# Two transformer-like blocks with attention, SSM, gMLP and conformer branches

A Trainium2 kernel in Tile, and a series of changes to it. Each change is traced through the code, then its result is given.

The kernel carries 1024 tokens of width 1024 through two blocks of gated branches, mostly holding activations feature-major as 128-partition pages of 1024 columns. `linear` loads weight columns, splits them into high and low F32R parts, and accumulates three matmuls per 128-row slice of the contraction (`mm3`) into a PSUM tile, which a callback such as `ev_z` evicts through the scalar and vector engines. Head projections go to DRAM tensors such as `self.fd` and are loaded again head by head. Generators such as `norms`, `unit_norm` and `mix` are advanced by those callbacks, so their instructions sit between the matmul groups. Recorded accesses to each tile order the engines, and each tag's `bufs` count limits how many of its tiles are live at once.

## The inputs

The reference program's inputs, by name, type and shape:

~~~text
x: float32 [1, 1024, 1024]
c: float32 [1, 1024]
w_mod: float32 [1, 1024, 6144]
b_mod: float32 [1, 6144]
norm1_g: float32 [1, 1024]
w_in: float32 [1, 1024, 3524]
ssm_a_re: float32 [1, 32, 64]
ssm_a_im: float32 [1, 32, 64]
ssm_log_dt: float32 [1, 32]
ssm_b_re: float32 [1, 32, 64, 16]
ssm_b_im: float32 [1, 32, 64, 16]
ssm_c_re: float32 [1, 32, 16, 64]
ssm_c_im: float32 [1, 32, 16, 64]
ssm_d: float32 [1, 512]
w_ssm_glu: float32 [1, 512, 2048]
b_ssm_glu: float32 [1, 2048]
kv_norm_g: float32 [1, 128]
idx_k_norm_g: float32 [1, 64]
w_uk: float32 [1, 128, 8, 64]
w_uv: float32 [1, 128, 8, 64]
w_attn_proj: float32 [1, 512, 1024]
w_out: float32 [1, 1024, 1024]
norm2_g: float32 [1, 1024]
w_ffn_gate: float32 [1, 1024, 2816]
w_ffn_up: float32 [1, 1024, 2816]
w_ffn_down: float32 [1, 2816, 1024]
final_g: float32 [1024]
norm_g_2: float32 [1, 1024]
w_in_2: float32 [1, 1024, 8200]
b_gate_2: float32 [1, 3072]
conv_w_2: float32 [1, 31, 512]
conv_b_2: float32 [1, 512]
conv_norm_g_2: float32 [1, 512]
conv_norm_b_2: float32 [1, 512]
w_a_2: float32 [1, 512, 1024]
gmlp_norm_g_2: float32 [1, 512]
w_s_2: float32 [1, 4, 128, 128]
b_s_2: float32 [1, 4, 128]
w_b_2: float32 [1, 512, 1024]
q_norm_g_2: float32 [1, 64]
k_norm_g_2: float32 [1, 64]
b_f_2: float32 [1, 8]
w_c_2: float32 [1, 512, 1024]
w_out_2: float32 [1, 1024, 1024]
~~~

## The kernel

This version passes the check below. Parts that the changes do not touch are left out, as marked.

~~~python
import math
from contextlib import ExitStack
import concourse.bass as bass
import concourse.tile as tile
from concourse import mybir
from concourse._compat import with_exitstack
F32 = mybir.dt.float32
F32R = mybir.dt.float32r
BF = mybir.dt.bfloat16
I32 = mybir.dt.int32
AF = mybir.ActivationFunctionType
OP = mybir.AluOpType
PSUM = bass.MemoryType.PSUM
DRAM = bass.MemoryType.DRAM
T = 1024
D = 1024
EPS = 1e-6
BIG = 1e30
NEG = -3.0e38
def f32(ap):
    return ap.bitcast(F32)
def pieces(n):
    if n <= 512:
        return [(0, n)]
    if n == 640:
        return [(0, 384), (384, 256)]
    return [(0, 512), (512, n - 512)]
def flat(x):
    return x.rearrange("p a b -> p (a b)")
def blocks(x, c=128):
    return x.rearrange("p (b c) -> p b c", c=c)
class Arena:
    def __init__(self, core, tag):
        self.core, self.tag, self.page, self.used, self.n = core, tag, None, T, 0
# ... lines 35 to 50 left out
class Core:
    def __init__(self, ctx, tc, I, out, dbg=None):
        self.tc, self.nc, self.I, self.out, self.dbg = tc, tc.nc, I, out, dbg
        self.sb = ctx.enter_context(tc.tile_pool(name="sb", bufs=1))
        self.ps = ctx.enter_context(tc.tile_pool(name="ps", bufs=1, space=PSUM))
        self.dr = ctx.enter_context(tc.tile_pool(name="dr", bufs=1, space=DRAM))
# ... lines 57 to 61 left out
    def pg(self, tag, dt=F32, bufs=1):
        return self.sb.tile([128, T], dt, name=tag, tag=tag, bufs=bufs)
    def sides(self, tag, n, dt=F32R):
        out = []
        for _ in range(2):
            ps = [blocks(self.pg(tag, dt, bufs=n), 512) for _ in range(n // 2)]
            out.append([ps[k // 2][:, k % 2] for k in range(n)])
        return out
    @staticmethod
    def cut(pages):
        return [[p[:, h * 512:h * 512 + 512] for p in pages] for h in range(2)]
    def pl(self):
        return self.ps.tile([128, 2, 512], F32, name="pl", tag="pl", bufs=2)
    def p1(self):
        return self.ps.tile([128, 512], F32, name="p1", tag="p1", bufs=4)
    def dram(self, shape, tag):
        return self.dr.tile(shape, F32, name=tag, tag=tag, bufs=1)
    def show(self, name, ap):
        if self.dbg is not None:
            self.dbg(name, ap)
    def ts(self, out, a, s1, s2=None, op0=OP.mult, op1=None, accum=None, eng=None):
        kw = {}
        if op1 is not None:
            kw["op1"] = op1
        if accum is not None:
            kw["accum_out"] = accum
        return (eng or self.nc.vector).tensor_scalar(out=out, in0=a, scalar1=s1, scalar2=s2, op0=op0, **kw)
    def tt(self, out, a, b, op, eng=None):
        return (eng or self.nc.vector).tensor_tensor(out=out, in0=a, in1=b, op=op)
    def stt(self, out, a, s, b, op0, op1):
        return self.nc.vector.scalar_tensor_tensor(out=out, in0=a, scalar=s, in1=b, op0=op0, op1=op1)
    def act(self, out, a, f=AF.Identity, bias=0.0, scale=1.0, accum=None):
        plain = isinstance(bias, float) and bias == 0.0 and isinstance(scale, float) and scale == 1.0
        if f == AF.Identity and plain and accum is None:
            return self.nc.scalar.copy(out, a)
        kw = {} if accum is None else {"accum_out": accum}
        return self.nc.scalar.activation(out, a, f, bias=bias, scale=scale, **kw)
    def load(self, out, src, after=None):
        i = self.nc.sync.dma_start(out, src)
        if after is not None:
            self.later(i, after)
        return i
    def later(self, inst, ref):
        self.tc.add_manual_dep(self.ins(inst), self.ins(ref).name,
                               mybir.DependencyInfo(mybir.DependencyClass.NoSync, mybir.DependencyReason.DATA),
                               reason="keeps memory free")
    @staticmethod
    def ins(i):
        return getattr(i, "ins", i)
    def split(self, hi, lo, src, scale=1.0, eng=None):
        self.act(hi, src, scale=scale)
        if scale == 1.0:
            return self.tt(lo, src, f32(hi), OP.subtract, eng)
        else:
            return self.stt(lo, src, scale, f32(hi), OP.mult, OP.subtract)
    def mm(self, out, a, b, start=True, stop=True):
        self.tick = self.nc.tensor.matmul(out, a, b, start=start, stop=stop, skip_group_check=True)
    def mm3(self, out, ah, al, bh, bl, start=True, stop=True):
        self.mm(out, ah, bh, start, False)
        self.mm(out, ah, bl, False, False)
        self.mm(out, al, bh, False, stop)
    def tp(self, out, a, n=128):
        return self.nc.tensor.transpose(out, a, self.ident[:n, :n])
    def wraw(self, w, r0, kt, c0, n):
        out = []
        for k in range(0, kt, 4):
            m = min(4, kt - k)
            raw = self.pg("wr", bufs=4).rearrange("p (k n) -> p k n", n=256)
            self.load(raw[:, :m, :n],
                      w[r0 + k * 128:r0 + (k + m) * 128, c0:c0 + n].rearrange("(k p) n -> p k n", p=128), self.wmark)
            out.append((k, m, raw))
        return out
    def wsplit(self, raw, kt, o, n):
        wh = blocks(self.pg("wh", F32R, bufs=2))
        wl = blocks(self.pg("wl", F32R, bufs=2))
        for k, m, r in raw:
            self.last_split = self.split(wh[:, k:k + m, :n], wl[:, k:k + m, :n], r[:, :m, o:o + n], eng=self.weng)
        return wh, wl
    def linear(self, w, cols, kt, xh, xl, evict, r0=0, half=None):
        groups, i = [], 0
        while i < len(cols):
            c0, n = cols[i]
            if i + 1 < len(cols) and n == 128 and cols[i + 1][0] == c0 + 128:
                groups.append([(i, 0, 128), (i + 1, 128, cols[i + 1][1])])
                i += 2
            else:
                groups.append([(i, 0, n)])
                i += 1
        for g in groups:
            raw = self.wraw(w, r0, kt, cols[g[0][0]][0], sum(n for _, _, n in g))
            for m, o, n in g:
                wh, wl = self.wsplit(raw, kt, o, n)
                p = self.pl() if half is None else self.p1()
                for h in range(2) if half is None else (half,):
                    o = p[:n, h] if half is None else p[:n]
                    for k in range(kt):
                        self.mm3(o, wh[:, k, :n], wl[:, k, :n], xh[h][k], xl[h][k], k == 0, k == kt - 1)
                    self.beats.append(self.tick)
                tick = self.tick
                evict(m, flat(p) if half is None else p)
                if half is None:
                    self.pace = tick
                    next(self.aside, None)
    def linear_t(self, w, c0, kt, xh, xl, evict):
        ws = []
        for j, (k, m, raw) in enumerate(self.wraw(w, 0, kt, c0, 256)):
            h, l = (self.pg(t, F32R, bufs=4) for t in ("wth", "wtl"))
            self.split(h, l, flat(raw), eng=self.nc.gpsimd if j else None)
            ws += [(blocks(h, 256)[:, i], blocks(l, 256)[:, i]) for i in range(m)]
        for i in range(8):
            if i % 2 == 0:
                p = blocks(self.p1(), 256)
            s = slice(i % 4 * 128, i % 4 * 128 + 128)
            for k in range(kt):
                self.mm3(p[:, i % 2], xh[i // 4][k][:, s], xl[i // 4][k][:, s], *ws[k], k == 0, k == kt - 1)
            if i % 4 == 3:
                self.pace = self.tick
            if i % 2 == 1:
                evict(i // 2, p)
            if i % 4 == 3:
                next(self.aside, None)
    def rsqrt_cols(self, ss, n):
        v = self.small([ss.shape[-1]])
        self.ts(v, ss, 1.0 / n, EPS, OP.mult, OP.add)
        return self.rsqrt(v)
    def rsqrt(self, v):
        w = v.shape[-1]
        r = self.small([w])
        a = self.small([w])
        ri = r.bitcast(I32)
        self.ts(ri, v.bitcast(I32), 1, None, OP.logical_shift_right)
        self.ts(ri, ri, -1.0, float(0x5F3759DF), OP.mult, OP.add)
        for _ in range(3):
# ... lines 195 to 197 left out
        return r
    def col_sums(self, parts, nparts=128, half=None):
        p = self.p1()
        i0, n = (0, 8) if half is None else (4 * half, 4)
        sq = parts[0]
        for more in parts[1:]:
            c = slice(128 * i0, 128 * (i0 + n))
            self.tt(sq[:, c], sq[:, c], more[:, c], OP.add, self.nc.gpsimd)
        for i in range(i0, i0 + n):
            self.mm(p[:, i - i0:i - i0 + 1], sq[:nparts, i * 128:(i + 1) * 128], self.ones[:nparts, 0:1])
        return p[:, 0:n]
    def row_bcast4(self, r):
        d = blocks(self.pg("diag")[:, :512])
        p = self.p1()
        self.act(d, r[:, :, None].to_broadcast([128, 4, 128]))
        for i in range(4):
            self.tp(p[:, i * 128:(i + 1) * 128], d[:, i])
        return p
    def row_bcast(self, r):
        d = self.pg("diag")
        p = self.pl()
        for h in range(2):
            s = slice(h * 512, h * 512 + 512)
            self.act(blocks(d[:, s]), r[:, 4 * h:4 * h + 4, None].to_broadcast([128, 4, 128]))
            for i in range(4):
                self.tp(p[:, h, i * 128:(i + 1) * 128], d[:, s][:, i * 128:(i + 1) * 128])
        return flat(p)
    def consts(self):
        nc = self.nc
        self.ones = self.small([128])
        nc.gpsimd.memset(self.ones, 1.0)
        self.ident = self.small([128])
        nc.gpsimd.memset(self.ident, 1.0)
        nc.gpsimd.affine_select(self.ident, self.ident, [[1, 128]], OP.is_equal, 0.0, base=0, channel_multiplier=-1)
        self.causal = self.small([256], BF)
        nc.gpsimd.memset(self.causal, 0.0)
        nc.gpsimd.affine_select(self.causal[:, 128:], self.causal[:, 128:], [[-1, 128]], OP.is_ge, BIG,
                                base=0, channel_multiplier=1)
    def vectors(self, items, eng=None):
        nc = self.nc
        raw = self.small([128])
        n0, where = 0, {}
        for name, aps in items:
            n = 0
            for c0, ap in aps if isinstance(aps, list) else [(0, aps)]:
                n, w = ap.shape
                (eng or nc.gpsimd).dma_start(raw[n0:n0 + n, c0:c0 + w], ap)
            where[name] = (n0, n)
            n0 += n
        p = self.p1()
        self.tp(p[:, :n0], raw[:n0], n0)
        v = self.small([n0])
        nc.vector.tensor_copy(v, p[:, :n0])
        return {k: v[:, a:a + n] for k, (a, n) in where.items()}
    def params(self):
        I = self.I
        def r(name):
            return I[name].flatten().rearrange("(n p) -> n p", p=128)
# ... lines 256 to 259 left out
    def params1(self):
        I = self.I
        def r(name):
            return I[name].flatten().rearrange("(n p) -> n p", p=128)
        def dup(name):
            a = I[name].flatten().rearrange("(n p) -> n p", n=1)
            return [(0, a), (64, a)]
# ... lines 267 to 269 left out
    def params2(self):
        I = self.I
        def r(name):
            return I[name].flatten().rearrange("(n p) -> n p", p=128)
# ... lines 274 to 276 left out
    def mod_setup(self):
        th = self.small([8])
        self.act(th, self.cond, AF.Tanh, scale=0.5)
        self.ts(th, th, 0.5, 0.5, OP.mult, OP.add)
        self.tt(self.cond, th, self.cond, OP.mult)
        self.mod = {}
    def mod_rows(self, part, k):
        return self.I["w_mod"][0][:, part * 1024:(part + 1) * 1024].rearrange("(p k) n -> p k n", k=8)[:, k]
    def mod_fast(self, part):
        p = self.p1()
        acc = self.pg("macc2", bufs=2)
# ... lines 288 to 323 left out
    def together(*todo):
        todo, done = list(todo), [0.0] * len(todo)
        while todo:
            for j, (steps, n) in reversed(list(enumerate(todo))):
                done[j] += n
                while done[j] >= 1:
                    done[j] -= 1
                    if next(steps, steps) is steps:
                        todo.pop(j), done.pop(j)
                        break
            yield
    def norm1(self):
        xnt = self.sb.tile([128, 8, T], F32, name="xnt", tag="xnt", bufs=1)
        for g in range(4):
            xt = [None, None]
            ss = self.small([2])
            for j in range(2):
                i = 2 * g + j
                x = self.pg("xt", bufs=8)
                xt[j] = x
                self.load(x, self.I["x"][0][i * 128:(i + 1) * 128])
                sq = self.pg("sqj")
                self.act(sq, x, AF.Square, accum=ss[:, j:j + 1])
            r = self.rsqrt_cols(ss, D)
            for j in range(2):
                i = 2 * g + j
                self.ts(xt[j], xt[j], r[:, j:j + 1])
                p = blocks(flat(self.pl()))
                for k in range(8):
                    self.tp(p[:, k], xt[j][:, k * 128:(k + 1) * 128])
                self.act(xnt[:, :, i * 128:(i + 1) * 128], p)
        scale = self.mod_fast(1)
        gs = self.small([8])
        self.stt(gs, scale, 1.0, self.v["norm1_g"], OP.add, OP.mult)
        for k in range(8):
            self.act(xnt[:, k], xnt[:, k], scale=gs[:, k:k + 1])
        shift = self.mod_fast(0)
        self.wmark = self.last_mod
        uh = self.sides("uh", 8)
        ul = self.sides("ul", 8)
        order = []
        for s in range(2):
            for k in range(8):
                u = xnt[:, k, 512 * s:512 * s + 512]
                i = self.act(uh[s][k], u, bias=shift[:, k:k + 1])
                if len(order) >= 2:
                    self.later(i, order[-2])
                order.append(self.stt(ul[s][k], u, shift[:, k:k + 1], f32(uh[s][k]), OP.add, OP.subtract))
        self.show("u", xnt)
        return uh, ul
    def proj1(self, uh, ul):
        nc = self.nc
        w = self.I["w_in"][0]
        ckv = self.pg("ckv")
        def ev_ckv(m, p):
            self.act(ckv, p)
        self.linear(w, [(1024, 128)], 8, uh, ul, ev_ckv)
        qi = [self.pg("qi", F32R, bufs=4) for _ in range(4)]
        def ev_qi(m, p):
            for j in range(2):
                a, b = slice(64 * j, 64 * j + 64), slice(64 - 64 * j, 128 - 64 * j)
                x = qi[2 * m + j]
                self.act(x[a], p[a])
                self.tt(x[b], p[a], f32(x[a]), OP.subtract)
        self.linear(w, [(1152, 128), (1280, 128)], 8, uh, ul, ev_qi)
        self.ssm_params()
        kiw = self.pg("kiw")
        def ev_ki(m, p):
            self.act(kiw[:68], p[:68])
        self.linear(w, [(1408, 68)], 8, uh, ul, ev_ki)
        sq = self.pg("sqn", bufs=2)
        self.act(sq, ckv, AF.Square)
        rc = self.rsqrt_cols(self.col_sums([sq]), 128)
        sq2 = self.pg("sqn", bufs=2)
        self.act(sq2[:64], kiw[:64], AF.Square)
        rk = self.rsqrt_cols(self.col_sums([sq2], 64), 64)
        self.cd = self.dram([128, T], "cd")
        kih = self.pg("kih", F32R)
        kil = self.pg("kil", F32R)
        wi = self.small([8, 4])
        for h in range(2):
            p = self.p1()
            for i in range(4):
                c = h * 512 + i * 128
                self.tp(p[:, i * 68:i * 68 + 68], kiw[:68, c:c + 128], 68)
            self.ts(wi[:, 4 * h:4 * h + 4], blocks(p[:, :272], 68)[:, :, 64:68], 1.0 / 16)
        def norms():
            kin = self.pg("kin")
            for h in range(2):
                c = slice(512 * h, 512 * h + 512)
                rb = self.row_bcast4(rk[:, 4 * h:4 * h + 4])
                self.stt(kin[:64, c], kiw[:64, c], self.v["idx_k_norm_g"][:64], rb[:64], OP.mult, OP.mult)
            self.act(kin[64:128], kin[:64])
            self.split(kih, kil, kin)
            self.show("kin", kin)
            yield
            for h in range(2):
                c = slice(512 * h, 512 * h + 512)
                rb = self.row_bcast4(rc[:, 4 * h:4 * h + 4])
                self.stt(ckv[:, c], ckv[:, c], self.v["kv_norm_g"], rb, OP.mult, OP.mult)
            self.load(self.cd, ckv)
            self.show("ckvn", ckv)
            yield
        norms = norms()
        self.xsd = self.dram([4, 8, 128, 128], "xsd")
        def ev_xs(m, p):
            x = self.pg("gst", bufs=2)
            self.act(x.rearrange("p (t j) -> p t j", t=8), p.rearrange("p (j t) -> p t j", t=8))
            for g in range(8):
                self.load(self.xsd[m, g].rearrange("(t c) j -> c t j", c=16), blocks(x[16 * g:16 * g + 16]))
            if m:
                next(norms, None)
        self.linear(w, [(128 * i, 128) for i in range(4)], 8, uh, ul, ev_xs)
        self.sc = self.index(qi, kih, kil, wi)
        for _ in self.aside:
            pass
        self.aside = self.together((self.ssm(), 1.4))
        self.qd = self.dram([4, 128, T], "qd")
        self.first_q = len(self.beats)
        self.qmarks = []
        def ev_q(m, p):
            x = self.pg("gst", bufs=2)
            self.qmarks.append(self.act(x, p))
            self.load(self.qd[m], x)
        self.linear(w, [(512 + 128 * i, 128) for i in range(4)], 8, uh, ul, ev_q)
        self.tg = self.dram([16, 128, T], "tg")
        def ev_g(m, p):
            g = self.pg("gst", bufs=2)
            self.mark = self.act(g, p, AF.Tanh, scale=0.5)
            self.load(self.tg[m], g)
            self.gates.append(self.mark)
# ... lines 455 to 484 left out
    def topk(self, sc):
# ... lines 486 to 500 left out
        def count(data, bound, op):
            for j, d in enumerate(data):
                self.ts(junk[:, :d.shape[1]], d, bound[:, j:j + 1], 0.0, op, OP.add, accum=cnt[:, j:j + 1])
# ... lines 504 to 510 left out
        H = self.small([6], I32)
# ... lines 512 to 528 left out
        L = self.small([6])
# ... lines 530 to 561 left out
    def to_float(self, f, key, m):
        self.ts(m, key, 31, -1, OP.arith_shift_right, OP.bitwise_xor)
        self.stt(f, m, -2 ** 31, key, OP.bitwise_or, OP.bitwise_xor)
    def cmul(self, o, a, b, t, eng=None):
        self.tt(t, a[1], b[1], OP.mult, eng)
        self.tt(o[0], a[0], b[0], OP.mult, eng)
# ... lines 568 to 571 left out
    def round_to(self, o, x, inv):
        magic = 12582912.0
        self.ts(o, x, inv, magic, OP.mult, OP.add)
        self.ts(o, o, -magic, None, OP.add)
# ... lines 576 to 593 left out
    def ssm_params(self):
        nc, I = self.nc, self.I
        gp = nc.gpsimd
        G = 32
# ... lines 598 to 708 left out
        for h in range(4):
            gs = slice(8 * h, 8 * h + 8)
            E = blocks(self.pg("s_E"))
            F = blocks(self.pg("s_F"))
# ... lines 713 to 723 left out
    def pair(self, tag, bufs=1):
        x = self.pg(tag, bufs=bufs)
        return blocks(x[:, :512]), blocks(x[:, 512:])
    def ssm_weights(self, f):
# ... lines 728 to 730 left out
        b4 = [128, 4, 8, 16]
        def outer(o, t, coefs, vecs, lo):
            o4 = o.rearrange("p g (k c) -> p g k c", c=16)
            t4 = t.rearrange("p g (k c) -> p g k c", c=16)
# ... lines 735 to 744 left out
        R = self.pg("s_R", bufs=2)
        ks = R[:, 768:832]
        R = blocks(R[:, :768], 192)
# ... lines 748 to 763 left out
    def ssm_part(self, f, R, O, Os, Tg):
        nc = self.nc
        gs = slice(4 * f, 4 * f + 4)
        E, F = self.pair("s_EF", 2)
# ... lines 768 to 808 left out
        def tok(x):
            return x.rearrange("p (t j) -> p j t", t=8)
# ... lines 811 to 831 left out
    def glu(self):
# ... lines 833 to 845 left out
        vals = {}
        def ev(m, p):
            i, gate = m // 2, m % 2
            if not gate:
                vals[i] = self.pg("g_val", bufs=2)
                self.act(vals[i], p, bias=b[:, i:i + 1], scale=0.5)
                return
            th = self.pg("g_th", bufs=2)
            tg = self.pg("g_tg", bufs=2)
            self.load(tg, self.tg[i])
            self.mark = self.act(th, p, AF.Tanh, scale=0.25, bias=hb[:, 8 + i:9 + i])
            self.stt(th, th, 1.0, vals[i], OP.add, OP.mult)
            self.ts(tg, tg, 1.0, None, OP.add, eng=self.nc.gpsimd)
            self.tt(th, tg, th, OP.mult, self.nc.gpsimd)
            self.load(self.m1[i], th)
            self.show(f"m1{i}", th)
# ... lines 862 to 865 left out
    def logits(self, hd, i):
# ... lines 867 to 869 left out
        L = self.pg("L", bufs=5)
# ... lines 871 to 886 left out
    def turn(self, hd, i):
# ... lines 888 to 896 left out
        L = hd.pop(("L", i))
# ... lines 898 to 904 left out
    def weigh(self, hd, g):
# ... lines 906 to 911 left out
        self.mark = hd["evict"](g, p)
    def attend(self, heads, aside=iter(())):
        todo = []
        def units():
# ... lines 916 to 942 left out
    def attention1_heads(self):
        nc = self.nc
        I = self.I
# ... lines 946 to 985 left out
        def head(h):
# ... lines 987 to 1000 left out
            self.tt(q[64:], x[64:], f32(q[64:]), OP.subtract, nc.gpsimd)
            def ev(g, p):
                c = slice(g * 256, g * 256 + 256)
                i = self.act(at[t][b, c], p[64:])
                self.tt(at[t][b, c], p[:64], at[t][b, c], OP.add)
                if hh == 1 and not ready:
                    self.atth.append(self.pg("atth", F32R, bufs=4))
                    self.attl.append(self.pg("attl", F32R, bufs=4))
                ready.append(g)
                if hh == 1 and g ^ 1 in ready:
                    c = slice(g // 2 * 512, g // 2 * 512 + 512)
                    self.split(self.atth[t][:, c], self.attl[t][:, c], at[t][:, c], eng=nc.gpsimd)
                return i
            def qk(out, qs, ks, stop):
                self.mm(out, q[:, qs], kh[:, ks], True, False)
                self.mm(out, q[:, qs], kl[:, ks], False, stop)
# ... lines 1017 to 1021 left out
    def merge1(self):
# ... lines 1023 to 1026 left out
        for s in range(2):
            c = slice(512 * s, 512 * s + 512)
            def ev(m, p):
                if m % 2 == 0:
                    tb[s] = self.pg("g_tg", bufs=2)
                    m1[s] = self.pg("g_val", bufs=2)
                    self.load(blocks(tb[s], 512), self.tg[8 + m:10 + m, :, c].rearrange("m p t -> p m t"))
                    self.load(blocks(m1[s], 512), self.m1[m:m + 2, :, c].rearrange("m p t -> p m t"))
                    tb[s], m1[s] = blocks(tb[s], 512), blocks(m1[s], 512)
                th = self.pg("g_th", bufs=2)[:, :512]
                self.stt(th, tb[s][:, m % 2], 1.0, p, OP.add, OP.mult)
                self.stt(th, m1[s][:, m % 2], 0.5, th, OP.mult, OP.add)
                self.split(self.mh[s][m], self.ml[s][m], th)
            self.linear(w, [(128 * i, 128) for i in range(8)], 4, self.cut(self.atth), self.cut(self.attl), ev, half=s)
    def add_squares(self, acc, x, k, scale=1.0, half=None):
        c = slice(0, T) if half is None else slice(512 * half, 512 * half + 512)
        if k < 2:
            if len(acc) <= k:
                acc.append(self.pg("sqa", bufs=4))
            self.act(acc[k][:, c], x[:, c], AF.Square, scale=scale)
            return
        s = self.pg("sqn", bufs=2)
        self.act(s[:, c], x[:, c], AF.Square, scale=scale)
        self.tt(acc[k % 2][:, c], acc[k % 2][:, c], s[:, c], OP.add, self.nc.gpsimd if k % 2 == 0 else None)
    def out1(self):
        I = self.I
# ... lines 1053 to 1072 left out
        for s in range(2):
            c = slice(512 * s, 512 * s + 512)
            def ev(m, p):
                if m % 2 == 0:
                    x = self.pg("xc", bufs=2).rearrange("p (i f) -> p i f", f=256)
                    self.load(x, I["x"][0][c, m * 128:m * 128 + 256].rearrange("(i p) f -> p i f", p=128), self.mark)
                    xs[s] = x
                h = self.h[m]
                q = blocks(self.p1())
                o = m % 2 * 128
                for i in range(4):
                    self.tp(q[:, i], xs[s][:, i, o:o + 128])
                self.act(h[:, c], flat(q))
                self.stt(h[:, c], p, g1[:, m:m + 1], h[:, c], OP.mult, OP.add)
                self.add_squares(acc, h, m, half=s)
                if s == 1 and m in (1, 4):
                    next(norms[0], None)
# ... lines 1090 to 1094 left out
    def ffn(self, uh, ul, norm):
        I = self.I
# ... lines 1097 to 1111 left out
                    def ev_g(m, p):
                        self.act(th[:, m], p, AF.Tanh, scale=0.5)
                        self.stt(th[:, m], th[:, m], 1.0, p, OP.add, OP.mult)
                        next(mods, None)
                    def ev_u(m, p):
                        self.tt(th[:, m], th[:, m], p, OP.mult)
                        self.split(fh[2 * pair + m][:, c], fl[2 * pair + m][:, c], th[:, m])
                        if m == 0:
                            next(norm, None)
# ... lines 1121 to 1131 left out
                def ev_g(m, p):
                    th = self.pg("f_th", bufs=2)
                    self.act(th, p, AF.Tanh, scale=0.5)
                    self.stt(th, th, 1.0, p, OP.add, OP.mult)
                    us[m] = th
                def ev_u(m, p):
                    th = us[m]
                    self.tt(th, th, p, OP.mult)
                    fh.append(self.pg("fh", F32R, bufs=6))
                    fl.append(self.pg("fl", F32R, bufs=6))
                    self.split(fh[-1], fl[-1], th)
                self.linear(wg, [(c0, 128), (c0 + 128, 128)], 8, uh, ul, ev_g)
                self.linear(wu, [(c0, 128), (c0 + 128, 128)], 8, uh, ul, ev_u)
            def ev_d(m, p):
                h = self.h[m]
                self.stt(h, p, g2[:, m:m + 1], h, OP.mult, OP.add)
# ... lines 1148 to 1197 left out
    def fox(self, hh, hl):
# ... lines 1199 to 1206 left out
        def forget(p):
            fp = self.pg("kiw")
            self.act(fp[:8], p[:8])
            yield
            p = self.p1()
            for i in range(8):
                self.tp(p[:, i * 8:i * 8 + 8], fp[:8, i * 128:(i + 1) * 128], 8)
            x, a, e, s, q, lf = (self.small([64]) for _ in range(6))
            self.tt(blocks(x, 8), blocks(p[:, :64], 8), bf[:, None, :].to_broadcast([128, 8, 8]), OP.add)
            self.ts(a, x, -1.0)
            self.tt(a, a, x, OP.min)
            self.act(e, a, AF.Exp)
            self.ts(s, e, 2.0, None, OP.add)
            nc.vector.reciprocal(s, s)
            self.tt(s, s, e, OP.mult)
            self.tt(a, s, s, OP.mult)
            self.ts(q, a, 2.0 / 17)
            for n in (15, 13, 11, 9, 7, 5, 3):
                self.stt(q, q, 2.0 / n, a, OP.add, OP.mult)
            self.stt(q, q, 2.0, s, OP.add, OP.mult)
            self.stt(lf, x, 0.0, q, OP.min, OP.subtract)
            yield
            p = self.pl()
            for i in range(8):
                self.tp(flat(p)[:8, i * 128:(i + 1) * 128], lf[:, i * 8:i * 8 + 8])
            cc = self.pg("kin")
            self.act(fp[:8], flat(p)[:8])
            nc.vector.tensor_tensor_scan(out=cc[:8], data0=fp[:8], data1=self.ones[:8, 0:1].to_broadcast([8, T]),
                                         initial=0.0, op0=OP.add, op1=OP.mult)
            self.load(self.cdram, cc[:8])
            self.show("c", cc[:8])
        pending = []
        def advance():
            for g in list(pending):
                if next(g, self) is self:
                    pending.remove(g)
        def start(g):
            advance()
            pending.append(g)
            next(g)
        self.linear(w, [(8192, 8)], 8, hh, hl, lambda m, p: start(forget(p)))
        gq = self.small([1])
        self.ts(gq, self.v["q_norm_g_2"], -0.125)
        self.fd = self.dram([4, 4, 2, 128, T], "fd")
        def unit_norm(g, j, gain, x, ss):
            r = self.rsqrt_cols(ss, 64)
            for i in range(2):
                y = blocks(x[i], 64)
                self.tt(y, y, r[:, 16 * i:16 * i + 16, None].to_broadcast([128, 16, 64]), OP.mult, nc.gpsimd)
            yield
            yield
            yield
            for f in range(2):
                hi = self.pg("xsh", F32R, bufs=2)
                lo = self.pg("xsl", F32R, bufs=2)
                for s in range(2):
                    q = self.p1()
                    for i in range(4):
                        o = 256 * i + 128 * f
                        self.tp(q[:, i * 128:(i + 1) * 128], x[s][:, o:o + 128])
                    cs = slice(512 * s, 512 * s + 512)
                    self.act(hi[:, cs], q, scale=gain)
                    self.stt(lo[:, cs], q, gain, f32(hi[:, cs]), OP.mult, OP.subtract)
                    yield
                for i, y in enumerate((hi, lo)):
                    self.load(self.fd[2 * g + f, j, i], f32(y))
        for j, (c0, gain) in enumerate(((6656, self.v["k_norm_g_2"]), (6144, gq))):
            for g in range(2):
                x = []
                ss = self.small([32])
                def ev(i, p):
                    advance()
                    if i % 2 == 0:
                        x.append(self.pg("xraw", bufs=5))
                    y = x[-1][:, 512 * (i % 2):512 * (i % 2) + 512]
                    self.act(y, flat(p))
                    sq = self.pg("sqk", bufs=2)[:, :512]
                    self.act(sq, y, AF.Square)
                    nc.vector.tensor_reduce(out=ss[:, 8 * i:8 * i + 8], in_=blocks(sq, 64), op=OP.add, axis=mybir.AxisListType.X)
                self.linear_t(w, c0 + 256 * g, 8, hh, hl, ev)
                start(unit_norm(g, j, gain, x, ss))
        for g in range(2):
            def ev_v(i, p):
                advance()
                if i % 2 == 0:
                    self.vst = self.pg("xsh", F32R, bufs=2), self.pg("xsl", F32R, bufs=2)
                hi, lo = (y[:, 512 * (i % 2):512 * (i % 2) + 512] for y in self.vst)
                self.split(hi, lo, flat(p))
                if i % 2 == 1:
                    for y, part in enumerate(self.vst):
                        for f in range(2):
                            self.load(blocks(self.fd[2 * g + f, 2, y])[:, 2 * i - 2:2 * i + 2],
                                      f32(blocks(part, 256)[:, :, 128 * f:128 * f + 128]))
            self.linear_t(w, 7168 + 256 * g, 8, hh, hl, ev_v)
        def ev_z(m, p):
            advance()
            sz = self.pg("xraw", bufs=5)
            self.act(sz, p, AF.Tanh, scale=0.5)
            self.stt(sz, sz, 1.0, p, OP.add, OP.mult)
            self.ts(sz, sz, 0.5, eng=nc.gpsimd)
            self.load(self.fd[m, 3, 0], sz)
        self.linear(w, [(7680 + 128 * t, 128) for t in range(4)], 8, hh, hl, ev_z)
    def fox_heads(self):
        nc = self.nc
        parts = {}
        self.xh, self.xl = [], []
        def head(h):
            t, hd = h // 2, h % 2
            b = slice(64 * hd, 64 * hd + 64)
            if hd == 0:
                vs = []
                for i in range(2):
                    v = self.pg("fvs", bufs=4)
                    for j in range(2):
                        self.load(blocks(v)[:, :, 64 * j:64 * j + 64],
                                  blocks(self.fd[t, 2, j])[:, :, 64 * i:64 * i + 64], self.mark)
                    vs.append(blocks(v.bitcast(F32R)))
                o = self.pg("ob", bufs=2)
                sz = self.pg("sz")
                self.load(sz, self.fd[t, 3, 0], self.mark)
                parts[t] = vs, sz, o
            vs, sz, o = parts[t]
            ready = []
            kh, kl, q = (self.pg(n, bufs=2) for n in ("kh", "kl", "qq"))
            for i in range(2):
                c = slice(64 * i, 64 * i + 64)
                self.load(kh[c], self.fd[t, 0, 0, b], self.mark)
                self.load(kl[c], self.fd[t, 0, 1, b], self.mark)
                self.load(q[c], self.fd[t, 1, i, b], self.mark)
            kh, kl, q = (x.bitcast(F32R) for x in (kh, kl, q))
            cj = self.pg("cj", bufs=2)
            self.load(cj, self.cdram[h:h + 1].to_broadcast([128, T]), self.mark)
            def ev(g, p):
                c = slice(g * 256, g * 256 + 256)
                i = self.act(o[b, c], p[64:])
                self.tt(o[b, c], p[:64], o[b, c], OP.add)
                if hd == 1 and not ready:
                    self.xh.append(self.pg("atth", F32R, bufs=4))
                    self.xl.append(self.pg("attl", F32R, bufs=4))
                ready.append(g)
                if hd == 1 and g ^ 1 in ready:
                    c = slice(g // 2 * 512, g // 2 * 512 + 512)
                    self.tt(o[:, c], o[:, c], sz[:, c], OP.mult, nc.gpsimd)
                    self.mark2 = self.split(self.xh[t][:, c], self.xl[t][:, c], o[:, c], eng=nc.gpsimd)
                return i
            def qk(out, qs, ks, stop):
                self.mm(out, q[:, qs], kh[:, ks], True, False)
                self.mm(out, q[:, qs], kl[:, ks], False, stop)
            return dict(qk=qk, bias=lambda i, n: cj[:, :n], diag=True,
                        v=lambda k: vs[hd][:, k], evict=ev)
        first = head(0)
        self.heads2 = [lambda: first] + [lambda h=h: head(h) for h in range(1, 8)]
        yield
    def gate(self, hh, hl, j, m, dst):
        def ev(_, p):
            self.mark = self.act(dst, p, AF.Tanh, scale=0.5, bias=self.hbg[:, 8 * j + m:8 * j + m + 1])
        self.linear(self.I["w_in_2"][0], [(1024 * j + 128 * m, 128)], 8, hh, hl, ev)
    def branch(self, src, scale, wname, j, hh=None, hl=None):
        w = self.I[wname][0]
        if src is None:
            xh, xl = self.xh, self.xl
        else:
            xh, xl = [], []
            for t in range(4):
                xh.append(self.pg("atth", F32R, bufs=4))
                xl.append(self.pg("attl", F32R, bufs=4))
                self.split(xh[t], xl[t], src[t], scale)
        for m in range(8):
            th = self.pg("g_th", bufs=2)
# ... lines 1376 to 1379 left out
            def ev_y(_, p):
                if self.mg[m] is None:
                    self.mg[m] = self.pg("mg", bufs=8)
                    self.stt(self.mg[m], th, 1.0, p, OP.add, OP.mult)
                else:
                    self.stt(th, th, 1.0, p, OP.add, OP.mult)
                    self.tt(self.mg[m], self.mg[m], th, OP.add, self.nc.gpsimd)
                if hh is None:
                    self.mh.append(self.pg("mh", F32R, bufs=8))
                    self.ml.append(self.pg("ml", F32R, bufs=8))
                    self.split(self.mh[m], self.ml[m], self.mg[m], 0.5)
            self.linear(w, [(128 * m, 128)], 4, self.cut(xh), self.cut(xl), ev_y)
    def gmlp(self, hh, hl):
        nc, I = self.nc, self.I
        w = I["w_in_2"][0]
        ws = self.pg("diag")
        self.load(blocks(ws[:, :512]), I["w_s_2"][0].rearrange("g t s -> t g s"), self.mark)
        nc.gpsimd.affine_select(blocks(ws[:, :512]), blocks(ws[:, :512]), [[0, 4], [-1, 128]], OP.is_ge, 0.0,
                                base=0, channel_multiplier=1)
        wst = self.pg("wst")
        p = blocks(self.p1())
        for g in range(4):
            self.tp(p[:, g], ws[:, g * 128:(g + 1) * 128])
        nc.vector.tensor_copy(wst[:, :512], flat(p))
        src = I["b_s_2"]
        self.load(blocks(wst[:, 512:]), bass.AP(tensor=src.tensor, offset=src.offset, ap=[[0, 128], [128, 4], [1, 128]]),
                  self.mark)
        v = [blocks(self.pg("gv", bufs=4), 512) for _ in range(4)]
        ss = self.small([2, 8])
        for g in range(2):
            def ev_v(i, p):
                x = v[i][:, :, 256 * g:256 * g + 256]
                self.act(x, p)
                for j in range(2):
                    self.act(self.pg("gj")[:, :256], x[:, j], AF.Square, accum=ss[:, g, 2 * i + j:2 * i + j + 1])
            self.linear_t(w, 5120 + 256 * g, 8, hh, hl, ev_v)
        self.bb = []
        def mix(t):
            if t == 0:
                self.tt(ss[:, 0], ss[:, 0], ss[:, 1], OP.add)
                r = self.rsqrt_cols(ss[:, 0], 512)
                for i in range(8):
                    x = v[i // 2][:, i % 2]
                    self.ts(x, x, r[:, i:i + 1], eng=nc.gpsimd)
            yield
            mx = self.pg("bb", bufs=4)
            for s in range(2):
                q = blocks(self.p1())
                for i in range(4):
                    self.mm(q[:, i], v[2 * s + i // 2][:, i % 2, t * 128:(t + 1) * 128], wst[:, t * 128:(t + 1) * 128])
                self.stt(blocks(mx[:, 512 * s:512 * s + 512]), q, self.v["gmlp_norm_g_2"][:, t:t + 1],
                         wst[:, None, 512 + 128 * t:640 + 128 * t].to_broadcast([128, 4, 128]), OP.mult, OP.add)
            self.bb.append(mx)
            yield
        steps = (None for t in range(4) for _ in mix(t))
        self.hold = []
        def ev_z(m, p):
            th = self.pg("gz", bufs=2)
            self.act(th, p, AF.Tanh, scale=0.5)
            self.stt(th, th, 1.0, p, OP.add, OP.mult)
            self.hold.append(th)
            next(steps)
        def ev_u(m, p):
            th = self.hold.pop(0)
            self.tt(th, th, p, OP.mult)
            next(steps)
            t = len(self.bb) - 1
            self.tt(self.bb[t], self.bb[t], th, OP.mult)
            self.show(f"bb{t}", self.bb[t])
        for t in range(4):
            self.linear(w, [(5632 + 128 * t, 128)], 8, hh, hl, ev_z)
            self.linear(w, [(4608 + 128 * t, 128)], 8, hh, hl, ev_u)
    def conv_in(self, hh, hl, norm):
        w = self.I["w_in_2"][0]
        self.ca = [self.pg("ca", bufs=4) for _ in range(4)]
        self.pace = self.tick
        def part(t0, half):
            c = slice(0, T) if half is None else slice(512 * half, 512 * half + 512)
            def ev_g(m, p):
                self.act(self.ca[t0 + m][:, c], p, AF.Tanh, scale=0.5)
                if m == 1:
                    next(norm, None)
            def ev_a(m, p):
                x = self.ca[t0 + m][:, c]
                self.stt(x, x, 1.0, p, OP.add, OP.mult)
# ... lines 1465 to 1469 left out
    def conformer(self):
# ... lines 1471 to 1523 left out
        yield
    def conformer_gate(self, hh, hl):
        def ev_z(m, p):
            z = self.pg("g_val", bufs=2)
            self.act(z, p, AF.Tanh, scale=0.5)
            self.stt(z, z, 1.0, p, OP.add, OP.mult)
            self.tt(self.ab[m], self.ab[m], z, OP.mult, self.nc.gpsimd)
            self.show(f"ab{m}", self.ab[m])
# ... lines 1532 to 1546 left out
            def out(c):
                self.tt(x[:, c], x[:, c], flat(p)[:, c], OP.add)
                self.load(self.out[0][i * 128:(i + 1) * 128, c], x[:, c])
# ... lines 1550 to 1611 left out
_INS = [
# ... lines 1613 to 1619 left out
def two_blocks(ctx: ExitStack, tc: tile.TileContext, ins, out):
    Core(ctx, tc, ins, out).run()
def kernel(**inputs):
# ... lines 1623 to 1629 left out
    for name in _INS:
        a = _np.ascontiguousarray(inputs[name])
        arrays[f"in_{name}_dram"] = a
        ins[name] = nc.dram_tensor(f"in_{name}_dram", a.shape, _mybir.dt.from_np(a.dtype), kind="ExternalInput").ap()
    out = nc.dram_tensor("out_0_dram", (1, T, D), F32, kind="ExternalOutput").ap()
# ... lines 1635 to 1639 left out
~~~

## The check

Each version is built for the chip and then run in the instruction-level simulator with its race detector on. The run must end, and the outputs must be finite and agree with the reference within bounds. A version can fail by a data race (a PSUM bank conflict among them), a semaphore race, a deadlock, NaN or inf, wrong values, a read of memory that it has not written, or a refusal by the build. The simulator fills memory that was never written with NaN and refuses most reads of bytes that still belong to an earlier tile. Tile gives a tile its slot at its first write; tiles of one tag take their slots in the order in which the code first writes them, while other ready work may be reordered; a deadlock over slots is found when the kernel is built.

## Change 1, to the kernel above

~~~diff
--- before.py
+++ after.py
@@ -1245,65 +1245,60 @@
             pending.append(g)
             next(g)
         self.linear(w, [(8192, 8)], 8, hh, hl, lambda m, p: start(forget(p)))
+        bo = self.small([2])
+        nc.gpsimd.memset(bo, 0.0)
+        nc.gpsimd.memset(bo[:64, 0:1], 1.0)
+        nc.gpsimd.memset(bo[64:, 1:2], 1.0)
         gq = self.small([1])
         self.ts(gq, self.v["q_norm_g_2"], -0.125)
         self.fd = self.dram([4, 4, 2, 128, T], "fd")
-        def unit_norm(g, j, gain, x, ss):
-            r = self.rsqrt_cols(ss, 64)
-            for i in range(2):
-                y = blocks(x[i], 64)
-                self.tt(y, y, r[:, 16 * i:16 * i + 16, None].to_broadcast([128, 16, 64]), OP.mult, nc.gpsimd)
+        def unit_norm(m, j, gain, p):
+            x = self.pg("xraw", bufs=4)
+            self.act(x, p)
+            sq = self.pg("sqk", bufs=2)
+            self.act(sq, x, AF.Square)
             yield
+            p = self.p1()
+            for i in range(8):
+                self.mm(p[:, 2 * i:2 * i + 2], sq[:, i * 128:(i + 1) * 128], bo)
+            r = self.rsqrt_cols(p[:, 0:16], 64)
+            rm = self.pg("rmk", bufs=2)
+            self.act(rm.rearrange("p (a c) -> p a c", c=64), r[:, :, None].to_broadcast([128, 16, 64]))
             yield
-            yield
-            for f in range(2):
-                hi = self.pg("xsh", F32R, bufs=2)
-                lo = self.pg("xsl", F32R, bufs=2)
-                for s in range(2):
-                    q = self.p1()
-                    for i in range(4):
-                        o = 256 * i + 128 * f
-                        self.tp(q[:, i * 128:(i + 1) * 128], x[s][:, o:o + 128])
-                    cs = slice(512 * s, 512 * s + 512)
-                    self.act(hi[:, cs], q, scale=gain)
-                    self.stt(lo[:, cs], q, gain, f32(hi[:, cs]), OP.mult, OP.subtract)
-                    yield
-                for i, y in enumerate((hi, lo)):
-                    self.load(self.fd[2 * g + f, j, i], f32(y))
+            for s in range(2):
+                rb = self.p1()
+                for i in range(4):
+                    k = 4 * s + i
+                    self.tp(rb[:, i * 128:(i + 1) * 128], rm[:, k * 128:(k + 1) * 128])
+                cs = slice(512 * s, 512 * s + 512)
+                self.stt(x[:, cs], x[:, cs], gain, rb, OP.mult, OP.mult)
+            hi = self.pg("xsh", F32R, bufs=2)
+            lo = self.pg("xsl", F32R, bufs=2)
+            self.split(hi, lo, x, eng=nc.gpsimd)
+            for i, y in enumerate((hi, lo)):
+                self.load(self.fd[m, j, i], f32(y))
         for j, (c0, gain) in enumerate(((6656, self.v["k_norm_g_2"]), (6144, gq))):
-            for g in range(2):
-                x = []
-                ss = self.small([32])
-                def ev(i, p):
-                    advance()
-                    if i % 2 == 0:
-                        x.append(self.pg("xraw", bufs=5))
-                    y = x[-1][:, 512 * (i % 2):512 * (i % 2) + 512]
-                    self.act(y, flat(p))
-                    sq = self.pg("sqk", bufs=2)[:, :512]
-                    self.act(sq, y, AF.Square)
-                    nc.vector.tensor_reduce(out=ss[:, 8 * i:8 * i + 8], in_=blocks(sq, 64), op=OP.add, axis=mybir.AxisListType.X)
-                self.linear_t(w, c0 + 256 * g, 8, hh, hl, ev)
-                start(unit_norm(g, j, gain, x, ss))
-        for g in range(2):
-            def ev_v(i, p):
-                advance()
-                if i % 2 == 0:
-                    self.vst = self.pg("xsh", F32R, bufs=2), self.pg("xsl", F32R, bufs=2)
-                hi, lo = (y[:, 512 * (i % 2):512 * (i % 2) + 512] for y in self.vst)
-                self.split(hi, lo, flat(p))
-                if i % 2 == 1:
-                    for y, part in enumerate(self.vst):
-                        for f in range(2):
-                            self.load(blocks(self.fd[2 * g + f, 2, y])[:, 2 * i - 2:2 * i + 2],
-                                      f32(blocks(part, 256)[:, :, 128 * f:128 * f + 128]))
-            self.linear_t(w, 7168 + 256 * g, 8, hh, hl, ev_v)
+            def ev(m, p):
+                start(unit_norm(m, j, gain, p))
+            self.linear(w, [(c0 + 128 * t, 128) for t in range(4)], 8, hh, hl, ev)
+        def ev_v(m, p):
+            advance()
+            x = self.pg("xraw", bufs=4)
+            self.act(x, p)
+            hi = self.pg("xsh", F32R, bufs=2)
+            lo = self.pg("xsl", F32R, bufs=2)
+            for s in range(2):
+                q = self.p1()
+                for i in range(4):
+                    self.tp(q[:, i * 128:(i + 1) * 128], x[:, (4 * s + i) * 128:(4 * s + i + 1) * 128])
+                self.split(hi[:, 512 * s:512 * s + 512], lo[:, 512 * s:512 * s + 512], q)
+            for i, y in enumerate((hi, lo)):
+                self.load(self.fd[m, 2, i], f32(y))
+        self.linear(w, [(7168 + 128 * t, 128) for t in range(4)], 8, hh, hl, ev_v)
         def ev_z(m, p):
-            advance()
-            sz = self.pg("xraw", bufs=5)
+            sz = self.pg("xraw", bufs=4)
             self.act(sz, p, AF.Tanh, scale=0.5)
             self.stt(sz, sz, 1.0, p, OP.add, OP.mult)
-            self.ts(sz, sz, 0.5, eng=nc.gpsimd)
             self.load(self.fd[m, 3, 0], sz)
         self.linear(w, [(7680 + 128 * t, 128) for t in range(4)], 8, hh, hl, ev_z)
     def fox_heads(self):
@@ -1346,8 +1341,8 @@
                 ready.append(g)
                 if hd == 1 and g ^ 1 in ready:
                     c = slice(g // 2 * 512, g // 2 * 512 + 512)
-                    self.tt(o[:, c], o[:, c], sz[:, c], OP.mult, nc.gpsimd)
-                    self.mark2 = self.split(self.xh[t][:, c], self.xl[t][:, c], o[:, c], eng=nc.gpsimd)
+                    self.tt(o[:, c], o[:, c], sz[:, c], OP.mult)
+                    self.mark2 = self.split(self.xh[t][:, c], self.xl[t][:, c], o[:, c], 0.5)
                 return i
             def qk(out, qs, ks, stop):
                 self.mm(out, q[:, qs], kh[:, ks], True, False)
~~~

The change computes fox's q, k and v projections feature-major through `linear`, takes head norms from a matmul with `bo`, and moves the gate's 0.5 from `ev_z` into the `split` of `fox_heads`. Two things are to be checked: whether `rm`, transposed, gives each feature row its own head's and token's `r`, and whether every pending `unit_norm` finishes without `advance` in `ev_z`.

In `unit_norm`, `x` has features on partitions, and `bo` is 1 in column 0 for rows 0–63 and in column 1 for rows 64–127. The matmul for token block i fills `p[:, 2 * i:2 * i + 2]`, so each token gets one sum of squares per head. Eight such matmuls share a bank; the Trainium skill's PSUM page says a first matmul clears status bits, not data, so earlier columns stay. `rm` repeats each of the 16 columns of `r` 64 times. Columns 128k to 128k+127 are therefore 64 copies for each head of block k, and their transpose puts head 0 on rows 0–63 and head 1 on rows 64–127, matching `x[:, cs]`.

`unit_norm` yields twice and needs three `next` calls, the first in `start`. The eighth one starts at `j` = 1, `m` = 3. `advance` in `ev_v` resumes it at `m` = 0 and ends it at `m` = 1. `forget` ended at the second `unit_norm`'s `start`, so `pending` is empty before `ev_z`. The 0.5 left out there enters once, in the `split` of `o`.

Verdict: it passes the check.

Result: the version passed the check.

## Change 2, to the kernel above

~~~diff
--- before.py
+++ after.py
@@ -1346,8 +1346,8 @@
                 ready.append(g)
                 if hd == 1 and g ^ 1 in ready:
                     c = slice(g // 2 * 512, g // 2 * 512 + 512)
-                    self.tt(o[:, c], o[:, c], sz[:, c], OP.mult, nc.gpsimd)
-                    self.mark2 = self.split(self.xh[t][:, c], self.xl[t][:, c], o[:, c], eng=nc.gpsimd)
+                    self.tt(o[:, c], o[:, c], sz[:, c], OP.mult)
+                    self.mark2 = self.split(self.xh[t][:, c], self.xl[t][:, c], o[:, c], 0.5)
                 return i
             def qk(out, qs, ks, stop):
                 self.mm(out, q[:, qs], kh[:, ks], True, False)
~~~

The change moves the `sz` multiply and the `lo` part of the split of `o` in `fox_heads` from `nc.gpsimd` to the vector engine and passes a scale of 0.5 to `split`. Two things are to be checked: whether the 0.5 of the `sz` gate enters `self.xh` and `self.xl` exactly once, and whether `split` with that scale makes `hi` and `lo` sum to the scaled `o`.

`ev_z` in `fox` writes `sz` as tanh of half of z, then forms (`sz` + 1) times `p`, then runs `self.ts(sz, sz, 0.5, eng=nc.gpsimd)`, and only then stores the page in `self.fd[m, 3, 0]`. `fox_heads` loads that page into `sz`, so the gate arrives with its 0.5 already in it. The new `self.tt(o[:, c], o[:, c], sz[:, c], OP.mult)` puts that factor into `o`. The `split` after it passes 0.5 again. `self.xh` and `self.xl` therefore carry 0.25 · (1 + tanh(z/2)) · z times the attention value, where 0.5 belongs: the factor enters twice.

Inside `split`, `hi` is `src` times 0.5 rounded to F32R, and the `else` arm computes `src` times 0.5 minus `hi`. The pair sums faithfully to the scaled `o`, so the surplus factor is kept exactly. All operands are SBUF pages, and the change of engine alters no value.

`branch` takes `self.xh, self.xl` through a linear projection, so this branch's `p` is half its size in `ev_y`, while the other terms of `self.mg` keep theirs. The sum is wrong.

Verdict: it gives wrong values.

Result: the version gave wrong values.

~~~text
output 0 (1, 1024, 1024): relative error 8.267e-02 (under 2e-2 is asked for); farthest at (0, 438, 892): 0.20333552360534668 for -18.744491577148438
~~~

## Change 3, on top of change 1

~~~diff
--- before.py
+++ after.py
@@ -162,24 +162,6 @@
                 if half is None:
                     self.pace = tick
                     next(self.aside, None)
-    def linear_t(self, w, c0, kt, xh, xl, evict):
-        ws = []
-        for j, (k, m, raw) in enumerate(self.wraw(w, 0, kt, c0, 256)):
-            h, l = (self.pg(t, F32R, bufs=4) for t in ("wth", "wtl"))
-            self.split(h, l, flat(raw), eng=self.nc.gpsimd if j else None)
-            ws += [(blocks(h, 256)[:, i], blocks(l, 256)[:, i]) for i in range(m)]
-        for i in range(8):
-            if i % 2 == 0:
-                p = blocks(self.p1(), 256)
-            s = slice(i % 4 * 128, i % 4 * 128 + 128)
-            for k in range(kt):
-                self.mm3(p[:, i % 2], xh[i // 4][k][:, s], xl[i // 4][k][:, s], *ws[k], k == 0, k == kt - 1)
-            if i % 4 == 3:
-                self.pace = self.tick
-            if i % 2 == 1:
-                evict(i // 2, p)
-            if i % 4 == 3:
-                next(self.aside, None)
     def rsqrt_cols(self, ss, n):
         v = self.small([ss.shape[-1]])
         self.ts(v, ss, 1.0 / n, EPS, OP.mult, OP.add)
@@ -1399,29 +1381,31 @@
         src = I["b_s_2"]
         self.load(blocks(wst[:, 512:]), bass.AP(tensor=src.tensor, offset=src.offset, ap=[[0, 128], [128, 4], [1, 128]]),
                   self.mark)
-        v = [blocks(self.pg("gv", bufs=4), 512) for _ in range(4)]
-        ss = self.small([2, 8])
-        for g in range(2):
-            def ev_v(i, p):
-                x = v[i][:, :, 256 * g:256 * g + 256]
-                self.act(x, p)
-                for j in range(2):
-                    self.act(self.pg("gj")[:, :256], x[:, j], AF.Square, accum=ss[:, g, 2 * i + j:2 * i + j + 1])
-            self.linear_t(w, 5120 + 256 * g, 8, hh, hl, ev_v)
+        v = []
+        acc = []
+        def ev_v(m, p):
+            x = self.pg("gv", bufs=4)
+            self.act(x, p)
+            v.append(x)
+            self.add_squares(acc, x, m)
+        self.linear(w, [(5120 + 128 * i, 128) for i in range(4)], 8, hh, hl, ev_v)
         self.bb = []
+        r = []
         def mix(t):
             if t == 0:
-                self.tt(ss[:, 0], ss[:, 0], ss[:, 1], OP.add)
-                r = self.rsqrt_cols(ss[:, 0], 512)
-                for i in range(8):
-                    x = v[i // 2][:, i % 2]
-                    self.ts(x, x, r[:, i:i + 1], eng=nc.gpsimd)
+                r.append(self.rsqrt_cols(self.col_sums(acc), 512))
+            vt = blocks(self.pg("vt", bufs=2))
+            for s in range(2):
+                q = blocks(self.p1())
+                for i in range(4):
+                    self.tp(q[:, i], v[t][:, (4 * s + i) * 128:(4 * s + i + 1) * 128])
+                self.tt(vt[:, 4 * s:4 * s + 4], q, r[0][:, 4 * s:4 * s + 4, None].to_broadcast([128, 4, 128]), OP.mult)
             yield
             mx = self.pg("bb", bufs=4)
             for s in range(2):
                 q = blocks(self.p1())
                 for i in range(4):
-                    self.mm(q[:, i], v[2 * s + i // 2][:, i % 2, t * 128:(t + 1) * 128], wst[:, t * 128:(t + 1) * 128])
+                    self.mm(q[:, i], vt[:, 4 * s + i], wst[:, t * 128:(t + 1) * 128])
                 self.stt(blocks(mx[:, 512 * s:512 * s + 512]), q, self.v["gmlp_norm_g_2"][:, t:t + 1],
                          wst[:, None, 512 + 128 * t:640 + 128 * t].to_broadcast([128, 4, 128]), OP.mult, OP.add)
             self.bb.append(mx)
~~~

The change removes `linear_t`, projects the gMLP's `v` feature-major through `linear`, and transposes and normalizes each block into `vt` inside `mix`. Two things are to be checked: whether `acc` holds the squares of all four blocks when `col_sums` reads it, and whether `vt` holds tokens on partitions with each token's `r[0]` applied, as the matmul with `wst` needs.

`linear` calls `ev_v` four times before it returns, with `m` from 0 to 3. `add_squares` squares blocks 0 and 1 straight into `acc[0]` and `acc[1]`, then adds block 2's squares to `acc[0]` and block 3's to `acc[1]`. `mix(0)` first runs at the `next(steps)` of the first `ev_z`, after that `linear`. `col_sums(acc)` adds `acc[1]` into `acc[0]` and takes eight matmuls with `self.ones`, one column per token block. All 512 features are in the sum, and 512 is the divisor passed to `rsqrt_cols`. Dependencies recorded on these tiles order the engines.

`v[t]` has features on partitions. The transpose of columns of block 4s+i gives tokens on partitions and features along `q[:, i]`. The multiply uses `r[0][:, 4 * s:4 * s + 4, None]`, so each token is scaled by its own column entry, with `q` the only PSUM input. `self.mm(q[:, i], vt[:, 4 * s + i], ...)` then contracts over the 128 tokens of that block, as `wst` needs. Four `gv` slots hold the four `v` pages through `mix(3)`, and two yields per `mix` meet the eight `next(steps)` calls.

Verdict: it passes the check.

Result: the version passed the check.

## Change 4, on top of change 3

~~~diff
--- before.py
+++ after.py
@@ -1323,8 +1323,8 @@
                 ready.append(g)
                 if hd == 1 and g ^ 1 in ready:
                     c = slice(g // 2 * 512, g // 2 * 512 + 512)
-                    self.tt(o[:, c], o[:, c], sz[:, c], OP.mult)
-                    self.mark2 = self.split(self.xh[t][:, c], self.xl[t][:, c], o[:, c], 0.5)
+                    self.tt(o[:, c], o[:, c], sz[:, c], OP.mult, nc.gpsimd)
+                    self.mark2 = self.split(self.xh[t][:, c], self.xl[t][:, c], o[:, c], eng=nc.gpsimd)
                 return i
             def qk(out, qs, ks, stop):
                 self.mm(out, q[:, qs], kh[:, ks], True, False)
~~~

The change puts the `sz` multiply and the `lo` part of the split of `o` in `fox_heads` on `nc.gpsimd` and drops the 0.5 scale from `split`. Two things are to be checked: whether the 0.5 of the `sz` gate still enters `self.xh` and `self.xl` exactly once, and whether every operand given to `nc.gpsimd` there lies in SBUF.

`ev_z` in the version it starts from writes tanh of half of z into `sz`, forms (`sz` + 1) times `p`, and stores that page in `self.fd[m, 3, 0]` with no further factor. Since 1 + tanh(z/2) is twice the sigmoid of z, the page that `fox_heads` loads into `sz` is twice the gate. In that version the gate's only factor of 0.5 stood in the `split` of `o`. Here `split` gets its default scale of 1.0: `hi` is a copy of `o`, and `lo` is `o` minus `hi`. The 0.5 enters zero times, and `self.xh` plus `self.xl` is twice the gated attention.

`o`, `sz`, `self.xh[t]` and `self.xl[t]` all come from `pg`, which allocates in `self.sb`. No PSUM operand reaches `nc.gpsimd`, so the move of engine is legal and changes no value.

`branch` projects the pair linearly, so `p` in `ev_y` is doubled for this branch alone. The 0.5 in `self.split(self.mh[m], self.ml[m], self.mg[m], 0.5)` scales the whole sum and was there before, so it cannot correct one addend.

Verdict: it gives wrong values.

Result: the version gave wrong values.

~~~text
output 0 (1, 1024, 1024): relative error 1.653e-01 (under 2e-2 is asked for); farthest at (0, 438, 892): -56.63970184326172 for -18.744491577148438
~~~

## Change 5, on top of change 3

~~~diff
--- before.py
+++ after.py
@@ -347,10 +347,13 @@
         for s in range(2):
             for k in range(8):
                 u = xnt[:, k, 512 * s:512 * s + 512]
-                i = self.act(uh[s][k], u, bias=shift[:, k:k + 1])
+                if s and k % 2:
+                    i = self.act(u, u, bias=shift[:, k:k + 1], scale=gs[:, k:k + 1])
+                else:
+                    i = self.ts(u, u, gs[:, k:k + 1], shift[:, k:k + 1], OP.mult, OP.add)
                 if len(order) >= 2:
                     self.later(i, order[-2])
-                order.append(self.stt(ul[s][k], u, shift[:, k:k + 1], f32(uh[s][k]), OP.add, OP.subtract))
+                order.append(self.split(uh[s][k], ul[s][k], u))
         self.show("u", xnt)
         return uh, ul
     def proj1(self, uh, ul):
@@ -390,19 +393,15 @@
                 self.tp(p[:, i * 68:i * 68 + 68], kiw[:68, c:c + 128], 68)
             self.ts(wi[:, 4 * h:4 * h + 4], blocks(p[:, :272], 68)[:, :, 64:68], 1.0 / 16)
         def norms():
+            rb = self.row_bcast(rk)
             kin = self.pg("kin")
-            for h in range(2):
-                c = slice(512 * h, 512 * h + 512)
-                rb = self.row_bcast4(rk[:, 4 * h:4 * h + 4])
-                self.stt(kin[:64, c], kiw[:64, c], self.v["idx_k_norm_g"][:64], rb[:64], OP.mult, OP.mult)
+            self.stt(kin[:64], kiw[:64], self.v["idx_k_norm_g"][:64], rb[:64], OP.mult, OP.mult)
             self.act(kin[64:128], kin[:64])
             self.split(kih, kil, kin)
             self.show("kin", kin)
             yield
-            for h in range(2):
-                c = slice(512 * h, 512 * h + 512)
-                rb = self.row_bcast4(rc[:, 4 * h:4 * h + 4])
-                self.stt(ckv[:, c], ckv[:, c], self.v["kv_norm_g"], rb, OP.mult, OP.mult)
+            rb = self.row_bcast(rc)
+            self.stt(ckv, ckv, self.v["kv_norm_g"], rb, OP.mult, OP.mult)
             self.load(self.cd, ckv)
             self.show("ckvn", ckv)
             yield
~~~

The change applies `gs` and `shift` to `xnt` in place before a plain `split` in `norm1`, and makes `norms` use one `row_bcast` per norm instead of two `row_bcast4` calls. Two things are to be checked: whether `gs` multiplies each element of `xnt` exactly once before `uh` and `ul`, and whether `row_bcast` can take its `pl` slot while `linear` runs.

`norm1` still runs its loop `self.act(xnt[:, k], xnt[:, k], scale=gs[:, k:k + 1])` over all eight k, right after `gs` is formed. Every element of `xnt` then already carries `gs`. The new inner loop takes `u` as a slice of that same `xnt` and multiplies by `gs[:, k:k + 1]` again before adding `shift`, through `self.ts` or, for odd k of the second half, through `self.act`. The 16 slices cover all of `xnt`. `uh` and `ul` are split from `u`, so they hold the normalized value times `gs` squared plus `shift`, where `gs` belongs once.

The tag `pl` has two slots. In `ev_xs`, `self.act` has read the projection's `p` before `next(norms, None)` runs. Among these tiles the order is p0, p1, the `rk` rows, p2, the `rc` rows, p3, and each finds a slot free at the latest when the tile two places earlier and those before it are released. Those are freed by the `act` into `x` or by the `stt` into `kin`, which wait for no later tile. That place holds.

`proj1` reads `uh` and `ul` in every projection printed, so the squared modulation reaches the first block.

Verdict: it gives wrong values.

Result: the version gave wrong values.

~~~text
output 0 (1, 1024, 1024): relative error 1.294e+00 (under 2e-2 is asked for); farthest at (0, 1022, 730): -9.49569034576416 for 361.927001953125
~~~
